# A change to a kernel

A Trainium2 kernel in raw Bass. Each change is traced through the code before it is run; then its result is given, and at the end why.

## The inputs

From the reference program:

~~~python
D_MODEL = 2048
BATCH = 1
SEQ = 512
DEPTH = 1
DEC_BATCH = 8
DEC_SEQ = 1
PAST_LEN = 2048
PAGE_SIZE = 128
D_ATT = D_MODEL // 2
D_LRU = D_MODEL - D_ATT
HEAD_DIM = 128
N_ATT_HEADS = D_ATT // HEAD_DIM
N_LRU_BLOCKS = 8
LRU_BLOCK = D_LRU // N_LRU_BLOCKS
CONV_W = 4
LRU_C = 8.0
D_FF = 4 * D_MODEL
Q_BLOCK = 128
D_IN_COLS = 3 * D_ATT + N_ATT_HEADS + 2 * D_LRU
EPS = 1e-6
NEG_INF = -1e30
kernel_name = 'hymba_rglru_fox_decode_step'
~~~

The reference program's inputs, by name, type and shape:

~~~text
x_prompt: float32 [1, 512, 2048]
x_sample: float32 [8, 1, 2048]
cache_k: float32 [1, 160, 128, 8, 128]
cache_v: float32 [1, 160, 128, 8, 128]
cache_logf: float32 [1, 160, 128, 8]
state_conv: float32 [1, 8, 3, 1024]
state_h: float32 [1, 8, 1024]
page_table: int32 [8, 16]
g_mix: float32 [1, 2048]
w_in: float32 [1, 2048, 5128]
b_f: float32 [1, 8]
w_conv: float32 [1, 4, 1024]
b_conv: float32 [1, 1024]
w_gate_a: float32 [1, 8, 128, 128]
b_gate_a: float32 [1, 1024]
w_gate_x: float32 [1, 8, 128, 128]
b_gate_x: float32 [1, 1024]
lru_lambda: float32 [1, 1024]
g_att_out: float32 [1, 1024]
g_lru_out: float32 [1, 1024]
w_out: float32 [1, 2048, 2048]
g_ffn: float32 [1, 2048]
w_up: float32 [1, 2048, 8192]
w_down: float32 [1, 8192, 2048]
g_final: float32 [2048]
~~~

## The kernel

This version passes the check below. Parts that the changes do not touch are left out, as marked.

~~~python
from contextlib import ExitStack
import concourse.bass as bass
from concourse import mybir
F32 = mybir.dt.float32
F32R = mybir.dt.float32r
I32 = mybir.dt.int32
U32 = mybir.dt.uint32
ALU = mybir.AluOpType
ACT = mybir.ActivationFunctionType
AX = mybir.AxisListType
P = 128
EPS = 1e-6
NEG = -1e30
LRU_C = 8.0
def hymba_step(nc, x_prompt, x_sample, cache_k, cache_v, cache_logf, state_conv, state_h, page_table,
               g_mix, w_in, b_f, w_conv, b_conv, w_gate_a, b_gate_a, w_gate_x, b_gate_x, lru_lambda,
               g_att_out, g_lru_out, w_out, g_ffn, w_up, w_down, g_final,
               y_prompt, y_sample, new_k_p, new_v_p, new_f_p, new_conv_p, new_h_p,
               new_k_s, new_v_s, new_f_s, new_conv_s, new_h_s):
    SEQ, D = x_prompt.shape[1], x_prompt.shape[2]
    NB = x_sample.shape[0]
# ... lines 22 to 24 left out
    KD = D // P
    NH, HD = cache_k.shape[3], cache_k.shape[4]
    DA = NH * HD
    NL = (D - DA) // P
    NPG = page_table.shape[1]
    FF = w_up.shape[2]
    CW = w_conv.shape[1]
    TT = SEQ // P
    SCALE = float(HD) ** -0.5
    CH = 8
    CF = 4
    NC = FF // P // CF
# ... lines 37 to 53 left out
    PROD = 7
    UPS, DOWNS = PROD * CF // 2, KD // 2
    OPS = UPS + DOWNS
    SLOT = tuple(i % 3 for i in range(UPS)) + (2, 0, 1, 2, 1, 0, 1, 2)
# ... lines 58 to 65 left out
    R_GATT, R_GLRU = R_LAM + NL, R_LAM + 2 * NL
    R_GMIX = R_GLRU + NL
    R_GFFN, R_GFIN = R_GMIX + KD, R_GMIX + 2 * KD
    assert R_GFIN + KD == P
    xT_spill = nc.dram_tensor("xT_spill", [P, KD, T], F32, kind="Internal").ap()
    with ExitStack() as ctx:
# ... lines 72 to 95 left out
        PRM = sb("PRM", [P, P])
# ... lines 97 to 114 left out
        XT = sb("XT", [P, TT, D], scope=first_scope)
        XS = sb("XS", [NB, D], scope=first_scope)
# ... lines 117 to 170 left out
        NMS = sb("NMS", [P, TT], scope=mix_scope)
        SUMS = sb("SUMS", [P, TT], scope=mix_scope)
# ... lines 173 to 193 left out
        RK = sb("RK", [P, TT + 1], scope=ffn_scope)
# ... lines 195 to 206 left out
        YT = sb("YT", [P, TT, D])
        YS = sb("YS", [NB, D])
# ... lines 209 to 259 left out
        c_first, scaled_done, combined_done = sem("c_first"), sem("scaled_done"), sem("combined_done")
        d_out = [sem(f"d_out{g}") for g in range(2)]
        yn_ready, y_t, yt_ready, ys_ready, y_out = (
            sem("yn_ready"), sem("y_t"), [sem(f"yt_ready{s}") for s in range(2)], [sem(f"ys_ready{s}") for s in range(2)],
            sem("y_out"))
        inverse_done = sem("inverse_done")
        y_scaled = [sem(f"y_scaled{s}") for s in range(2)]
# ... lines 267 to 275 left out
        def op_count(c, i):
            return OPS * c - UPS + i
        def up_count(c, n):
            return UPS * (c - 1) + n
        def pair_count(c, j):
            return CF // 2 * (c - 1) + j
        def scaled_count(n, q):
            return 4 * n + q + 1
# ... lines 284 to 291 left out
        def after_21(n):
            return 5 * n + 5
        def out_count(c, n, m):
            return KD // 2 * c + 2 * n + m - 1
        XR0_LOADS = len(range(0, KD, NXR))
        def load_count(c, pos):
            b = LOADS[pos]
            base = XR0_LOADS if b == NB_RAW - 1 else 0
            if isinstance(c, int) and c == 0:
                return 16 * LOADS[10:pos + 1].count(b)
            return 16 * (base + PER_CHUNK[b] * c + (PER_DOWN[b] - PER_CHUNK[b] + LOADS[:pos + 1].count(b)))
        def slot_free(c, i):
            if isinstance(c, int) and c == 0 and i < UPS + 3:
                return tile_done, T_F + (3, 3, 4)[i - UPS]
            prev = max(n for n in range(i - OPS, i) if SLOT[n % OPS] == SLOT[i])
            if prev < 0:
                return down_done, KD * (c - 1) + 2 * (prev + OPS - UPS + 1)
            if prev >= UPS:
                return down_done, KD * c + 2 * (prev - UPS + 1)
            return up_done, up_count(c, prev + 1)
        def op_block(i):
            if i >= UPS:
                return DOWN_BLOCK[i - UPS]
            return BLOCKS[i // PROD][(0, 1, 1, 3, 2, 3, 0)[i % PROD]]
        def op_load(i):
            return 10 + i - UPS if i >= UPS else 5 * (i // PROD) + {0: 0, 3: 3, 6: 4}[i % PROD]
        half = [slice(0, HT), slice(HT, T)]
        E0 = KD - 4
        TOKENS = [slice(0, 2 * P), slice(2 * P, T)]
        def split_tile(e):
            return E0 + e % 4, e // 4
# ... lines 323 to 329 stand in the diff
        def pair_view(pair):
            return PS[:, 2 * pair:2 * pair + 2, 0:HT]
        S_AT = [(4, 0), (4, 128), (5, 0), (6, 0)]
        P_AT = [0, 128, 384, 768]
        PT_BANK = [(4, 0), (5, 0), (6, 0), (6, 256)]
        PT_AT = [0, 512, 896, 1152]
        VALUES_AT = {(1, 21): 0, (2, 21): 4, (3, 21): 8}
        OLDER_AT = {(0, 21): 12}
        MT_PS, MAX_PS = PS[0:NH, 6, P:2 * P], PS[:, 6, 2 * P:2 * P + NH]
        MT_LAST, MAX_LAST = PS[0:NH, 4, 3 * P:4 * P], PS[:, 5, 3 * P:3 * P + NH]
        GATE_ROWS = PS[:, :, :].rearrange("p b n -> p (b n)")[:, 5 * 512 - HT:5 * 512 - HT + 2 * T]
        GATE_PARTS = ((0, slice(0, HT)), (0, slice(HT, T)), (1, slice(0, 512 - HT)), (1, slice(512 - HT, T)))
        VO = PS[:, 7, 0:2 * HD]
        VO_COLS = PS[:, 7, 2 * HD:2 * HD + NH]
        mrg = [qcur[:, 64 * n:64 * n + 64].rearrange("p (h b) -> p h b", h=NH) for n in range(8)]
        merge_e = qcur[:, 5 * 64:7 * 64]
        block = ctx.enter_context(nc.Block())
        @block.sync
        def _(sp):
            def load_unit(n, half, src, peeled=False):
                slot, w = at(n, half)
                if not peeled:
                    sp.wait_ge(lo_done, 2 * w + slot - 1)
                for part in range(2):
                    load_part(slot, src, part)
            def load_part(slot, src, part):
                raw = RAW[:, slot, :].rearrange("p (k c) -> p k c", c=src.shape[2])
                n = src.shape[1] // 2
                ks = slice(part * n, (part + 1) * n)
                sp.dma_start(raw[:, ks, :], src[:, ks, :]).then_inc(raw_full[slot], 16)
            def cols(view, c):
# ... lines 361 to 370 left out
            load_unit(0, 0, cols(w_in_v, 0), True)
            load_unit(1, 0, cols(w_in_v, P), True)
            load_unit(2, 0, cols(w_in_v, 2 * P))
# ... lines 374 to 382 left out
            load_unit(3, 0, cols(w_in_v, 3 * P))
            with sp.Fori(1, NH // 2 - 1) as j:
                load_unit(2, j, cols(w_in_v, P * (2 * j + 2)))
                load_unit(3, j, cols(w_in_v, P * (2 * j + 3)))
            load_unit(U_L, 0, cols(w_in_v, DA))
            load_unit(U_L + 1, 0, cols(w_in_v, 2 * DA))
# ... lines 389 to 394 left out
            def out_cols(u):
                rows = slice(NH, KD) if u < CH else slice(0, NH)
                c = P * out_tile(u % CH, 0)
                return w_out_v[:, rows, c:c + 2 * P]
            def step(i, head, prev, nxt, older=True):
# ... lines 400 to 403 left out
                for q in range(4):
# ... lines 405 to 408 left out
                    if head:
                        src = [lambda: cols(w_in_v, COL_X + P * i), lambda: cols(w_in_v, COL_G + P * i),
                               lambda: cols(w_in_v, DA + P * (i + 1)) if nxt else out_cols(0),
                               lambda: cols(w_in_v, 2 * DA + P * (i + 1)) if nxt else out_cols(1)][q]()
# ... lines 413 to 470 left out
            for n in range(CF):
                load_unit(U_F + n, 0, cols(w_up_v, P * n))
# ... lines 473 to 478 left out
                return f_lo, op_count(c, i) + 1
            def sums_of(c, j, n):
                return f_sum, 4 * pair_count(c, j) + n
            def up_block(c, j, r, after):
                ks, m = ((slice(0, KB), 0), (slice(0, KB), 1), (slice(KB, KD), 1), (slice(KB, KD), 0), (slice(KB, KD), 1))[r]
                block(c, 5 * j + r, lambda: w_up_v[:, ks, bass.ds(P * (CF * c + 2 * j + m), P)], after)
            def up_blocks(c):
                up_block(c, 0, 0, lo_of(c - 1, UPS + 4))
                up_block(c, 0, 1, lo_of(c - 1, UPS + 6))
                up_block(c, 0, 2, lo_of(c - 1, UPS + 5))
                up_block(c, 0, 3, lo_of(c - 1, UPS + 7))
                up_block(c, 1, 1, lo_of(c - 1, UPS + 5))
                up_block(c, 1, 2, lo_of(c - 1, UPS + 5))
                up_block(c, 0, 4, sums_of(c, 0, 3))
                up_block(c, 1, 0, lo_of(c, 4))
                up_block(c, 1, 3, lo_of(c, 6))
                up_block(c, 1, 4, sums_of(c, 1, 3))
            def down_blocks(c):
                if isinstance(c, int) and c == 0:
                    after = [(lo_done, U_F + 3), (lo_done, U_F + 4), (lo_done, U_F + 4), (lo_done, U_F + 4)]
                else:
                    after = [lo_of(c, 5), sums_of(c, 0, 4), lo_of(c, PROD + 5), lo_of(c, PROD + 6)]
                after += [lo_of(c, UPS + 2), lo_of(c, UPS + 1), lo_of(c, UPS + 3), lo_of(c, UPS)]
                for d in range(DOWNS):
                    block(c, 10 + d, lambda: w_down_v[one(c), :, :, 2 * P * d:2 * P * (d + 1)].rearrange("a p k c -> p (a k) c"), after[d])
            down_blocks(0)
            with sp.Fori(1, NC) as c:
# ... lines 506 to 517 stand in the diff
            sp.wait_ge(k_out, NH * 16)
            sp.wait_ge(v_out, NH * 16)
        @block.gpsimd
        def _(pool):
            pool.memset(ident[:, :], 0.0).then_inc(consts_ready, 1)
            pool.memset(ones[:, :], 1.0).then_inc(consts_ready, 1)
            pool.memset(maskneg[:, :].bitcast(F32), 0.0).then_inc(consts_ready, 1)
            pool.wait_ge(consts_ready, 3)
            pool.affine_select(out=ident_r[:, :], in_=ident_r[:, :], compare_op=ALU.not_equal, fill=1.0, base=0,
                               pattern=[[-1, P]], channel_multiplier=1).then_inc(consts_ready, 1)
            pool.affine_select(out=maskneg[:, :], in_=maskneg[:, :], compare_op=ALU.is_ge, fill=NEG, base=0,
                               pattern=[[-1, P]], channel_multiplier=1).then_inc(consts_ready, 1)
            pool.wait_ge(x_t, KD)
            pool.wait_ge(xs_t, 1)
            pool.wait_ge(ss0_ready, 1)
            pool.affine_select(out=low[:, :], in_=ones[:, :], compare_op=ALU.is_gt, fill=0.0, base=0,
                               pattern=[[-1, P]], channel_multiplier=1).then_inc(masks_ready, 1)
            pool.affine_select(out=tri[:, :], in_=ones[:, :], compare_op=ALU.is_ge, fill=0.0, base=0,
                               pattern=[[1, P]], channel_multiplier=-1).then_inc(masks_ready, 1)
            later_v = later[:, :].rearrange("p (b n) -> p b n", b=NB)
            pool.wait_ge(masks_ready, 2)
            pool.affine_select(out=later_v, in_=low[:, :].rearrange("p (b n) -> p b n", b=NB), compare_op=ALU.is_gt,
                               fill=0.0, base=NPG, pattern=[[NPG, NB], [0, NPG]], channel_multiplier=-1)\
                .then_inc(masks_ready, 1)
            pool.dma_start(IDX[:, :], page_table.rearrange("b (n a) -> (b n) a", a=1).bitcast(U32)).then_inc(gather_in, 16)
            pool.wait_ge(gather_in, 16)
            pool.indirect_dma_start(LG[:, :, :].rearrange("p k h -> p (k h)"), None,
                                    cache_logf[0].rearrange("g k h -> g (k h)"),
# ... lines 546 to 607 left out
            pool.wait_ge(up_done, UPS * (NC - 1))
# ... lines 609 to 613 left out
        def _(act):
# ... lines 615 to 624 left out
            def root(g, dst, banks, tiles):
                act.wait_ge(ss_done, g)
                nc.scalar.activation(dst.rearrange("p (a t) -> p a t", a=2), PS[:, banks:banks + 2, 0:HT],
                                     ACT.Sqrt, scale=1.0 / (P * tiles), bias=EPS).then_inc(root_ready, 1)
            def head_hi(k):
                nc.scalar.activation(XH[:, k, 0:T if k >= NH else SEQ], A[:, k, 0:T if k >= NH else SEQ], ACT.Copy,
                                     scale=PRM[:, R_GATT + k:R_GATT + k + 1]).then_inc(xh_ready, 1)
# ... lines 632 to 709 left out
            nc.scalar.activation(FT[:, :, :], PS[:, 6, 0:TT * NH].rearrange("p (j h) -> p j h", j=TT), ACT.Copy,
                                 scale=-1.0 / SCALE).then_inc(cum_ready, 1)
# ... lines 712 to 721 left out
            def gates(h, next_hi, broadcast_query):
# ... lines 723 to 728 left out
                nc.scalar.activation(PT[:, 0:T], PR[:, 0:T], ACT.Tanh, scale=CPOS[:, one(h)])
                nc.scalar.activation(PR[:, 0:T], PR[:, 0:T], ACT.Exp, scale=CNEG[:, one(h)]).then_inc(decay_done, 1)
# ... lines 731 to 737 left out
            def softmax(h):
                act.wait_ge(nm_ready, h + 1)
                for t in range(TT):
                    bank, c = S_AT[t]
                    n = (t + 1) * P
                    ins = nc.scalar.activation(PR[:, P_AT[t]:P_AT[t] + n], PS[:, bank, c:c + n], ACT.Exp,
                                               scale=SCALE, bias=NMS[:, t:t + 1], accum_out=SUMS[:, t:t + 1])
# ... lines 745 to 765 left out
            def step(i, head, prev, older=True, final=False):
                def broadcast_query():
                    if head:
# ... lines 769 to 771 left out
                        nc.scalar.activation(QB[:, :].rearrange("p (a n) -> p a n", a=2), PS[:, 4:6, :], ACT.Copy,
                                             scale=SCALE).then_inc(qb_ready, 1)
# ... lines 774 to 866 left out
            head_square(7)
            act.wait_ge(att_ready, NH)
            for k in range(4):
                head_hi(k)
                head_square(NH + k)
            lru_out(3)
            out_hi(5)
            for k in range(4, NH):
                head_hi(k)
                head_square(NH + k)
            lru_out(4)
            out_hi(6)
            act.wait_ge(merge_sub, 1)
            nc.scalar.activation(merge_e[:, :], merge_e[:, :], ACT.Exp).then_inc(merge_exp, 1)
            values_out(NB - 1)
            values_in_place(NB - 1)
            lru_out(5)
            out_hi(7)
            root(1, RSL, 4, NL)
            act.wait_ge(merged, 1)
            nc.scalar.activation(XH[:, 0:NH, SEQ:T], MG, ACT.Copy).then_inc(sample_hi, 1)
            root(2, RSA, 6, NH)
            lru_out(6)
            out_hi(8)
            act.wait_ge(tail_t, 1)
            nc.scalar.activation(KROW.rearrange("p (a n) -> p a n", a=2), PS[0:NB, 4:6, :], ACT.Copy)
            nc.scalar.activation(VROW.rearrange("p (a n) -> p a n", a=2), PS[0:NB, 6:8, :], ACT.Copy).then_inc(tail_ready, 1)
# ... lines 894 to 900 stand in the diff
                nc.scalar.activation(XH[:, k, :], A[:, k, :], ACT.Copy,
                                     scale=PRM[:, R_GFFN + k:R_GFFN + k + 1]).then_inc(xh_ready, 1)
            for u in range(CH):
                if u < CH - 1:
                    out_hi(CH + u + 2)
                for a in (2 * u, 2 * u + 1):
                    act.wait_ge(x_final, a + 1)
                    act.wait_ge(acc_used, a + 1)
                    nc.scalar.activation(SQ[:, a % 2, :], A[:, OUT_ORDER[a], :], ACT.Square).then_inc(acc_sq, 1)
                    if a < NH:
                        ffn_hi(OUT_ORDER[a])
            act.wait_ge(tile_done, T_F)
            for a in range(NH, KD):
                ffn_hi(OUT_ORDER[a])
            def ring_hi(c, i):
                act.wait_ge(*slot_free(c, i))
                b = op_block(i)
                if i < UPS and i % PROD in (1, 2, 4, 5):
                    act.wait_ge(f_sum, 4 * pair_count(c, i // PROD) + {1: 1, 2: 2, 4: 3, 5: 4}[i % PROD])
                else:
                    act.wait_ge(f_raw[b], load_count(c, op_load(i)))
                nc.scalar.activation(RING_H[SLOT[i]], RB[b], ACT.Copy).then_inc(f_hi, 1)
            def squares(n, sl):
                nc.scalar.activation(hf[:, n, sl], hf[:, n, sl], ACT.Square)
                act.drain()
                nc.scalar.activation(HH[:, n, sl], hf[:, n, sl], ACT.Copy).then_inc(h_ready, 1)
            def hidden(c, j, q):
                m, s = QUARTERS[q]
                act.wait_ge(scaled_done, scaled_count(pair_count(c, j), q))
# ... lines 930 to 947 left out
            def down(c, first=False):
                if not first:
                    hidden(c, 1, 3)
                for d in range(DOWNS - 1):
                    ring_hi(c, UPS + d + 1)
                    if d == DOWNS - 2:
# ... lines 954 to 958 left out
            def combined_hi(g):
                act.wait_ge(t_raw, g + 1)
                ks = slice(4 * g, 4 * g + 4)
                for n, s in enumerate((1.0, -1.0, -1.0)):
                    nc.scalar.activation(TH[n][:, ks, :], TF[n][:, ks, :], ACT.Copy, scale=s).then_inc(t_hi, 1)
            for n in range(CF):
# ... lines 965 to 968 left out
                if n == CF - 1:
                    ring_hi(0, UPS)
# ... lines 971 to 974 left out
                squares(n, slice(0, T))
# ... lines 976 to 978 left out
            with act.Fori(1, NC - 1) as c:
# ... lines 980 to 982 left out
            for j in range(2):
                up_pair(NC - 1, j)
            hidden(NC - 1, 1, 3)
            def y_rows(k):
                act.wait_ge(y_t, k + 3)
                nc.scalar.activation(YT[:, :, k * P:(k + 1) * P], PS[:, 4 + k % 2, :].rearrange("p (j f) -> p j f", j=TT), ACT.Copy)\
                    .then_inc(yt_ready[k % 2], 1)
            def ys_rows(k):
                bank = 6 + k % 4 // 2
                act.wait_ge(y_t, k + 4)
                nc.scalar.activation(YS[:, k * P:(k + 2) * P], PS[0:NB, bank, 0:2 * P], ACT.Copy).then_inc(ys_ready[bank - 6], 1)
            def y_split(e):
                t, h = split_tile(e)
                act.wait_ge(y_t, E0 + 2 + e + 1)
                nc.scalar.activation(YT[:, 2 * h:2 * h + 2, t * P:(t + 1) * P],
                                     PS[:, 4, 2 * P * h:2 * P * (h + 1)].rearrange("p (j f) -> p j f", j=2), ACT.Copy)\
                    .then_inc(yt_ready[0], 1)
            def ys_split(t):
                bank = 6 + t % 4 // 2
                act.wait_ge(y_t, E0 + 2 + 4 + t - E0 + 2)
                nc.scalar.activation(YS[:, t * P:(t + 2) * P], PS[0:NB, bank, 0:2 * P], ACT.Copy).then_inc(ys_ready[bank - 6], 1)
            def square_split(e):
                t, h = split_tile(e)
                act.wait_ge(d_out[0], added(e))
# ... lines 1007 to 1009 left out
                nc.scalar.activation(GA[:, e % 2, TOKENS[h]], A[:, t, TOKENS[h]], ACT.Copy, scale=PRM[:, R_GFIN + t:R_GFIN + t + 1])\
                    .then_inc(yn_ready, 1)
            for k in range(E0):
                if k % 2 == 0 and k < E0 - 2:
                    ring_hi(NC - 1, UPS + k // 2 + 1)
                square_out(k)
                act.wait_ge(y_t, k + 1)
                nc.scalar.activation(GA[:, k % 2, :], A[:, k, :], ACT.Copy, scale=PRM[:, R_GFIN + k:R_GFIN + k + 1])\
                    .then_inc(yn_ready, 1)
                if k % 2 == 0 and k:
                    y_rows(k - 2)
                if k % 4 == 3:
                    ys_rows(k - 3)
                if k % 4 == 1 and k > 1:
                    ys_rows(k - 3)
                if k in (E0 - 3, E0 - 2):
                    ring_hi(NC - 1, UPS + k - E0 + DOWNS + 1)
            square_split(0)
            y_rows(E0 - 2)
            square_split(1)
            ys_rows(E0 - 2)
            square_split(2)
            y_split(0)
            square_split(3)
            square_split(4)
            y_split(2)
            act.wait_ge(ms_read, 4)
            nc.scalar.activation(RK[:, 0:2], MS[:, 0:2], ACT.Sqrt).then_inc(root_ready, 1)
            square_split(5)
            square_split(6)
            y_split(4)
            square_split(7)
            ys_split(E0)
            y_split(6)
            act.wait_ge(ms_read, 5)
            nc.scalar.activation(RK[:, 2:], MS[:, 2:], ACT.Sqrt).then_inc(root_ready, 1)
            ys_split(E0 + 2)
# ... lines 1047 to 1054 stand in the diff
            def split_lo(n, half):
                slot, w = at(n, half)
                dve.wait_ge(hi_done, 2 * w + slot + 1)
                V.tensor_tensor(WL[slot][:, :], RAW[:, slot, :], WH[slot][:, :].bitcast(F32), ALU.subtract)\
                    .then_inc(lo_done, 1)
            def tile_wait(n, half):
                slot, w = at(n, half)
                dve.wait_ge(tile_done, 2 * w + slot + 1)
                return slot
            def inverse(y, m):
                V.reciprocal(y, y)
                dve.drain()
                V.tensor_tensor(m, m, y, ALU.mult)
                dve.drain()
                V.scalar_tensor_tensor(m, m, -0.5, y, ALU.mult, ALU.mult)
                dve.drain()
                return V.scalar_tensor_tensor(y, m, 1.5, y, ALU.add, ALU.mult)
            def inverse_root(g, y, m, banks, tiles):
                dve.wait_ge(root_ready, g)
                V.tensor_scalar(m.rearrange("p (a t) -> p a t", a=2), PS[:, banks:banks + 2, 0:HT], 1.0 / (P * tiles), EPS,
                                ALU.mult, ALU.add).then_inc(ms_read, 1)
                return inverse(y, m)
            def head_lo(k):
                dve.wait_ge(xh_ready, KD + (k + NH) % KD + 1)
                w = T if k >= NH else SEQ
                V.scalar_tensor_tensor(XL[:, k, 0:w], A[:, k, 0:w], PRM[:, R_GATT + k:R_GATT + k + 1],
                                       XH[:, k, 0:w].bitcast(F32), ALU.mult, ALU.subtract).then_inc(xl_ready, 1)
            V.memset(BF[:, :], 0.0)
# ... lines 1083 to 1093 left out
            V.tensor_scalar(MS0[:, :], MS0[:, :], 1.0 / D, EPS, ALU.mult, ALU.add).then_inc(ms0_ready, 1)
# ... lines 1095 to 1447 left out
            def ring_lo(c, i):
                dve.wait_ge(f_hi, op_count(c, i) + 1)
                V.tensor_tensor(RING_L[SLOT[i]], RB[op_block(i)], RING_H[SLOT[i]].bitcast(F32), ALU.subtract).then_inc(f_lo, 1)
# ... lines 1451 to 1473 left out
            def combine(c, j, dst, src, bank, products_done):
                dve.wait_ge(up_done, up_count(c, PROD * j + products_done))
                V.tensor_tensor(dst, src, PS[:, bank, 0:HT], ALU.add).then_inc(combined_done, 1)
            def quarter(j, m, s):
                return hf[:, 2 * j + m, half[s]]
            def scaled_quarter(j, q, src=None):
                m, s = QUARTERS[q]
                dst = quarter(j, m, s)
                V.scalar_tensor_tensor(dst, dst if src is None else src, 0.0, RS[:, half[s]], ALU.min if m else ALU.max,
                                       ALU.mult).then_inc(scaled_done, 1)
# ... lines 1484 to 1490 left out
            def up_pair(c, j):
# ... lines 1492 to 1494 left out
                else:
                    add_rows(c - 1, DOWNS - 1, 1)
                ring_lo(c, g + 2)
                if j:
                    quarter_lo(c, j - 1, 2)
                ring_lo(c, g + 3)
# ... lines 1501 to 1505 left out
                ring_lo(c, g + 4)
                combine(c, j, quarter(j, 0, 1), quarter(j, 1, 0), 2, 3)
                sum_4(c, j)
                ring_lo(c, g + 5)
                quarter_11(c, j)
                ring_lo(c, g + 6)
                dve.wait_ge(combined_done, after_5(n))
# ... lines 1513 to 1515 left out
                ring_lo(c, g + 7)
# ... lines 1517 to 1519 left out
                dve.wait_ge(combined_done, after_6(n))
# ... lines 1521 to 1523 left out
                if j == 0:
                    ring_lo(c, g + 8)
                    sum_2(c, 1)
                quarter_lo(c, j, 1)
            def add_rows(c, d, m, pair=None):
                pair = (2 if d % 2 == 0 else 0) + m if pair is None else pair
                dve.wait_ge(down_done, KD * c + 2 * d + m + 1)
                rows = A[:, 2 * d + m, :].rearrange("p (a t) -> p a t", a=2)
                V.tensor_tensor(rows, rows, pair_view(pair), ALU.add).then_inc(d_out[pair // 2], 1)
            def down(c, first=False):
# ... lines 1534 to 1537 left out
                for d in range(DOWNS):
                    if d:
                        add_rows(c, d - 1, 0)
                        add_rows(c, d - 1, 1)
                    if d < DOWNS - 1:
                        ring_lo(c, UPS + d + 1)
# ... lines 1544 to 1549 left out
                    if d == DOWNS - 2:
                        sum_1(c + 1, 0)
                        ring_lo(c + 1, 0)
                    if d == DOWNS - 1:
                        ring_lo(c + 1, 1)
                    if d == DOWNS - 1:
                        add_rows(c, d, 0)
# ... lines 1557 to 1574 left out
            def combined_lo(g, sets=(0, 1, 2)):
                ks = slice(4 * g, 4 * g + 4)
# ... lines 1577 to 1598 left out
            def tile_lo(n):
                hidden_lo(0, n, slice(0, T), n + 1)
# ... lines 1601 to 1613 left out
            ring_lo(0, UPS)
# ... lines 1615 to 1618 left out
            combined_lo(1, (2,))
            down(0, True)
            with dve.Fori(1, NC - 1) as c:
                for j in range(2):
                    up_pair(c, j)
                down(c)
            for j in range(2):
                up_pair(NC - 1, j)
            last_quarter(NC - 1, 1)
            quarter_lo(NC - 1, 1, 2)
            quarter_lo(NC - 1, 1, 3)
            def y_rows(k):
                dve.wait_ge(y_t, k + 3)
                V.tensor_copy(YT[:, :, k * P:(k + 1) * P], PS[:, 5, :].rearrange("p (j f) -> p j f", j=TT)).then_inc(yt_ready[1], 1)
            def y_split(e):
                t, h = split_tile(e)
                dve.wait_ge(y_t, E0 + 2 + e + 1)
                V.tensor_copy(YT[:, 2 * h:2 * h + 2, t * P:(t + 1) * P],
                              PS[:, 5, 2 * P * h:2 * P * (h + 1)].rearrange("p (j f) -> p j f", j=2)).then_inc(yt_ready[1], 1)
            def add_split(e):
                t, h = split_tile(e)
                dve.wait_ge(down_done, KD * (NC - 1) + E0 + e + 1)
                V.tensor_tensor(A[:, t, half[h]], A[:, t, half[h]], PS[:, split_bank(e), 0:HT], ALU.add).then_inc(d_out[0], 1)
            def scaled_rows(j, cols):
                V.tensor_scalar(YT[:, j, cols], YT[:, j, cols], RK[:, j:j + 1], None, ALU.mult).then_inc(y_scaled[1], 1)
            left, right = slice(0, D // 2), slice(D // 2, D)
            V.memset(MS[:, :], 1.0)
# ... lines 1646 to 1656 stand in the diff
            add_split(2)
            y_split(1)
            add_split(3)
            add_split(4)
            dve.wait_ge(ss_done, 4)
            V.tensor_scalar(MS[:, 0:2], PS[:, 7, 2 * P:2 * P + 2], 1.0 / D, EPS, ALU.mult, ALU.add).then_inc(ms_read, 1)
            y_split(3)
            dve.wait_ge(root_ready, 4)
            inverse(RK[:, 0:2], MS[:, 0:2]).then_inc(inverse_done, 1)
            add_split(5)
            dve.wait_ge(inverse_done, 2)
            dve.wait_ge(yt_ready[0], E0 // 2 + 2)
            dve.wait_ge(yt_ready[1], E0 // 2 + 2)
            scaled_rows(0, left)
            add_split(6)
            scaled_rows(0, right)
            y_split(5)
# ... lines 1674 to 1693 stand in the diff
            def products(xh, xl, wh, wl, dsts, kts, insert={}, first=True, last=True, ready=None):
                for n, k in enumerate(kts):
                    if ready and n in ready:
                        pe.wait_ge(*ready[n])
                    for x in (xh, xl):
                        for c in range(2):
                            mm(dsts[c], wh(k), x[:, k, c * HT:(c + 1) * HT], start=first and n == 0 and x is xh, stop=False)
                    for f in insert.get(2 * n, ()):
                        f()
                    for c in range(2):
                        ins = mm(dsts[c], wl(k), xh[:, k, c * HT:(c + 1) * HT], start=False, stop=last and n == len(kts) - 1)
                    if n < len(kts) - 1:
                        for f in insert.get(2 * n + 1, ()):
                            f()
                return ins
            def unit(n, half, tile, tile_half, insert={}, kts=range(KD), first=True, last=True, ready=None, halves=False):
                slot, w = at(n, half)
                pair, tw = at(tile, tile_half)
                if halves:
                    pe.wait_ge(part_lo, 1)
                    ready = {KD // 2: (lo_done, 2 * w + slot + 1)}
                if first:
                    if not halves:
                        pe.wait_ge(lo_done, 2 * w + slot + 1)
                    if not (isinstance(tw, int) and tw == 0):
                        pe.wait_ge(tile_out[pair], tw)
                ins = products(XH, XL, lambda k: WH[slot][:, k * P:(k + 1) * P], lambda k: WL[slot][:, k * P:(k + 1) * P],
                               [PS[:, 2 * pair + c, 0:HT] for c in range(2)], kts, insert, first, last, ready)
# ... lines 1722 to 1726 left out
            def out_products(u, m, kts, insert={}, ready=None):
# ... lines 1728 to 1730 left out
                if kts[0] == k0:
                    pe.wait_ge(tile_out[pair], tw)
                last = kts[-1] == k0 + NH - 1
                ins = products(XH, XL, lambda k: WH[slot][:, (2 * (k - k0) + m) * P:(2 * (k - k0) + m + 1) * P],
                               lambda k: WL[slot][:, (2 * (k - k0) + m) * P:(2 * (k - k0) + m + 1) * P],
                               [PS[:, 2 * pair + c, 0:HT] for c in range(2)], kts, insert, kts[0] == k0, last, ready)
# ... lines 1737 to 1744 left out
            def unit_pair(n, kts, base, first=True, last=True, lag=3):
                for t in range(len(kts) + lag):
                    for m, i in ((n, t), (n + 1, t - lag)):
                        if 0 <= i < len(kts):
                            unit(m, 0, m, 0, kts=[kts[i]], ready={0: (xl_ready, base + kts[i] + 1)},
                                 first=first and i == 0, last=last and i == len(kts) - 1)
# ... lines 1751 to 1932 left out
            def step(i, head, prev, older=True, final=False):
# ... lines 1934 to 1989 left out
                for q in range(4):
                    insert = {n: places(q, n) for n in range(2 * KD)}
                    if final and q == 3:
                        unit(U_L + q, 2 * i, U_L + q, 2 * i, insert, kts=range(NH, KD), last=False).then_inc(xn_freed, 1)
                        for f in insert[KD - 1]:
                            f()
                        unit(U_L + q, 2 * i, U_L + q, 2 * i, {n - KD: f for n, f in insert.items() if n >= KD},
                             kts=range(0, NH), first=False)
# ... lines 1998 to 2047 left out
            for n in range(CF):
                if n == 0:
                    unit(U_F, 0, T_F, 0, {21: [residual_sums]}, kts=OUT_ORDER, ready={a: (xl_ready, 2 * KD + a + 1) for a in range(KD)})
                else:
                    unit(U_F + n, 0, T_F + n, 0)
            FIRST, SECOND = slice(0, HT), slice(HT, T)
# ... lines 2054 to 2057 left out
            def up_pair(c, j):
                n = pair_count(c, j)
                for q in range(PROD):
# ... lines 2061 to 2066 left out
                    if q == 0:
                        if j == 0:
                            pe.wait_ge(d_out[0], out_count(c, 0, 0))
                        else:
                            pe.wait_ge(scaled_done, scaled_count(n - 1, 0))
                    if j == 0 and q == 2:
                        pe.wait_ge(d_out[0], out_count(c, 0, 1))
                    if j and q == 1:
                        pe.wait_ge(combined_done, after_12(n - 1))
                    if j and q == 2:
                        pe.wait_ge(combined_done, after_21(n - 1))
                    if q == 3:
                        pe.wait_ge(c_first, n + 1)
                    if q == 4:
                        pe.wait_ge(combined_done, after_6(n))
                    if q == 5:
                        pe.wait_ge(combined_done, after_5(n))
                    if q == 6:
                        pe.wait_ge(combined_done, after_22(n))
                    dst = PS[:, BANK[q], 0:HT]
                    for k in range(KB):
                        w = slice(k * P, (k + 1) * P)
# ... lines 2089 to 2092 left out
            def down_tile(c, d, m, pair, kts, rows={}):
                i = UPS + d
                wh, wl = RING_H[SLOT[i]], RING_L[SLOT[i]]
                return products(HH, HL, lambda k: wh[:, (2 * k + m) * P:(2 * k + m + 1) * P], lambda k: wl[:, (2 * k + m) * P:(2 * k + m + 1) * P],
                                [PS[:, 2 * pair + c2, 0:HT] for c2 in range(2)], kts, insert=rows, first=kts[0] == 0, last=kts[-1] == CF - 1)
# ... lines 2098 to 2100 left out
                else:
                    pe.wait_ge(hl_ready, CF + 2 * CF * (c - 1) + (4, 4, 7, 8)[k])
            def down(c):
                for d in range(DOWNS):
                    pe.wait_ge(f_lo, op_count(c, UPS + d) + 1)
                    pairs = (2, 3) if d % 2 == 0 else (0, 1)
                    if isinstance(c, int) and c == 0 and d == 0:
                        pe.wait_ge(ms_read, 3)
                    if isinstance(c, int) and c == 0 and d == 1:
                        for p in range(2):
                            pe.wait_ge(tile_out[p], (T_F + CF - p + 1) // 2)
                    elif d == 1:
                        pe.wait_ge(scaled_done, scaled_count(2 * c - 1, 0))
                        pe.wait_ge(combined_done, after_21(2 * c - 1))
                    if d == 0:
                        if not (isinstance(c, int) and c == 0):
                            pe.wait_ge(d_out[1], out_count(c, 0, 1))
                        for kts in ([0, 1], [2], [3]):
                            for k in kts:
                                hidden_wait(c, k)
                            for m in range(2):
                                ins = down_tile(c, d, m, pairs[m], kts)
                                if kts == [3]:
                                    ins.then_inc(down_done, 1)
                    else:
                        for m in range(2):
                            if d > 1:
                                pe.wait_ge(d_out[pairs[m] // 2], out_count(c, d // 2, m))
                            down_tile(c, d, m, pairs[m], range(CF)).then_inc(down_done, 1)
            def y_rows(j, n):
                bank = 6 + n // 2
                pe.wait_ge(yn_ready, 4 * j + n + 1)
                if not (isinstance(j, int) and 4 * j + n < 2):
                    pe.wait_ge(yt_ready[n % 2], 2 * j + n // 2)
                if n % 2 == 0 and not (isinstance(j, int) and j == 0):
                    pe.wait_ge(ys_ready[bank - 6], j)
                tr(PS[0:NB, bank, (n % 2) * P:(n % 2 + 1) * P], GA[:, n % 2, SEQ:T], ident[:, :])
                for t in range(TT):
                    ins = tr(PS[:, 4 + n % 2, t * P:(t + 1) * P], GA[:, n % 2, t * P:(t + 1) * P], ident[:, :])
                ins.then_inc(y_t, 1)
            down(0)
            for j in range(2):
                up_pair(1, j)
            down(1)
            with pe.Fori(2, NC - 1) as c:
                for j in range(2):
                    up_pair(c, j)
                down(c)
            for j in range(2):
                up_pair(NC - 1, j)
# ... lines 2151 to 2172 stand in the diff
                for t in tiles:
                    ins = mm(dst[:, t:t + 1], src[:, t * P:(t + 1) * P], ones[:, 0:1], start=first and t == tiles[0], stop=not first,
                             skip_group_check=True)
                if TT - 1 in tiles:
                    ins = mm(dst[0:NB, TT:TT + 1], src[:, SEQ:T], ones[:, 0:1], start=False, stop=not first, skip_group_check=True)
                return ins
            def y_split(e):
                t, h = split_tile(e)
                bank = 6 + t % 4 // 2
                pe.wait_ge(yn_ready, E0 + e + 1)
                pe.wait_ge(yt_ready[e % 2], E0 // 2 + e // 2)
                if h:
                    if t % 2 == 0:
                        pe.wait_ge(ys_ready[bank - 6], E0 // 4)
                    tr(PS[0:NB, bank, (t % 2) * P:(t % 2 + 1) * P], GA[:, e % 2, SEQ:T], ident[:, :])
                for j in (2 * h, 2 * h + 1):
                    ins = tr(PS[:, 4 + e % 2, j * P:(j + 1) * P], GA[:, e % 2, j * P:(j + 1) * P], ident[:, :])
                ins.then_inc(y_t, 1)
            def half_sums():
                pe.wait_ge(ys_ready[1], E0 // 4)
                pe.wait_ge(acc_used, KD + E0 + 5)
                token_sums(ACC[:, :], (0, 1), PS[:, 7, 2 * P:2 * P + 2], True)
                pe.wait_ge(acc_sq, KD + E0 + 4)
                token_sums(SQ[:, 1, :], (0, 1), PS[:, 7, 2 * P:2 * P + 2], False).then_inc(ss_done, 1)
            def split_products(e, insert):
                t, h = split_tile(e)
                i = UPS + t // 2
                pe.wait_ge(f_lo, op_count(c, i) + 1)
                pe.wait_ge(d_out[0], added(e - 4) if e >= 4 else added(-2 if e % 2 == 0 else -1))
                dst = PS[:, split_bank(e), 0:HT]
                for k in range(CF):
                    w = slice((2 * k + t % 2) * P, (2 * k + t % 2 + 1) * P)
# ... lines 2205 to 2210 left out
            split_products(0, {1: [lambda: y_rows(E0 // 4 - 1, 2)]})
            split_products(1, {1: [lambda: y_rows(E0 // 4 - 1, 3)]})
            for e in range(2, 8):
                split_products(e, {1: [lambda: y_split(e - 2)], 0: [half_sums] if e == 5 else []})
            pe.wait_ge(ms_read, 4)
            y_split(6)
            pe.wait_ge(d_out[0], added(7))
# ... lines 2218 to 2221 left out
            y_split(7)
# ... lines 2223 to 2225 left out
def kernel(**inputs):
# ... lines 2227 to 2230 left out
    B, S, D = a['x_prompt'].shape
    NB, S1 = a['x_sample'].shape[:2]
    L, _, _, H, HD = a['cache_k'].shape
    CW1, DL = a['state_conv'].shape[2:]
    outs = [(B, S, D), (NB, S1, D),
# ... lines 2236 to 2243 left out
~~~

## The check

Each version is built for the chip and then run in the instruction-level simulator with its race detector on. The run must end, and the outputs must be finite and agree with the reference within bounds. A version can fail by a data race, a semaphore race, a deadlock, NaN or inf, wrong values, a read of memory that it has not written, or a refusal by the build. The simulator fills memory that was never written with NaN and refuses most reads of bytes that still belong to an earlier tile.

## Change 1, to the kernel above

~~~diff
--- before.py
+++ after.py
@@ -323,7 +323,7 @@
         def split_bank(e):
             return (0, 2, 1, 3)[e % 4]
         def added(e):
-            return KD // 2 * (NC - 1) + E0 + e + 1
+            return KD // 2 * (NC - 1) + E0 - 2 + e + 1
         QUARTERS = ((0, 0), (1, 1), (0, 1), (1, 0))
         def x_rows(j, c):
             return A[:, 4 * c:4 * c + 4, j * P:(j + 1) * P]
@@ -506,12 +506,9 @@
                 up_blocks(c)
                 down_blocks(c)
             left, right = slice(0, D // 2), slice(D // 2, D)
-            for j, cols, engine, done in ((0, left, 1, 1), (0, right, 1, 2), (1, left, 1, 3), (1, right, 1, 4),
-                                          (2, left, 1, 5), (3, left, 0, 1), (2, right, 1, 6), (3, right, 0, 2)):
-                sp.wait_ge(y_scaled[engine], done)
+            for j, cols, done in ((0, left, 1), (0, right, 2), (1, left, 3), (1, right, 4), (2, left, 5), (3, right, 6), (2, right, 7)):
+                sp.wait_ge(y_scaled[1], done)
                 sp.dma_start(y_prompt[0, j * P:(j + 1) * P, cols], YT[:, j, cols]).then_inc(y_out, 16)
-            sp.wait_ge(y_scaled[1], 7)
-            sp.dma_start(y_sample[:, 0, :], YS[:, :]).then_inc(y_out, 16)
             sp.wait_ge(y_out, (2 * TT + 1) * 16)
             sp.wait_ge(logf_out, 2 * 16)
             sp.wait_ge(tail_out, 7 * 16)
@@ -894,7 +891,7 @@
             lru_out(7)
             out_hi(9)
             def square_out(k):
-                act.wait_ge(d_out[0], KD // 2 * (NC - 1) + k + 1)
+                act.wait_ge(d_out[1 if k < 2 else 0], KD // 2 * (NC - 1) + k - (0 if k < 2 else 2) + 1)
                 act.wait_ge(acc_used, KD + k + 1)
                 nc.scalar.activation(SQ[:, k % 2, :], A[:, k, :], ACT.Square).then_inc(acc_sq, 1)
             def ffn_hi(k):
@@ -1047,8 +1044,12 @@
             act.wait_ge(yt_ready[0], E0 // 2 + 4)
             act.wait_ge(yt_ready[1], E0 // 2 + 4)
             act.wait_ge(inverse_done, 3)
-            for cols in (slice(0, D // 2), slice(D // 2, D)):
-                nc.scalar.activation(YT[:, 3, cols], YT[:, 3, cols], ACT.Copy, scale=RK[:, 3:4]).then_inc(y_scaled[0], 1)
+            nc.scalar.activation(YT[:, 3, 0:D // 2], YT[:, 3, 0:D // 2], ACT.Copy, scale=RK[:, 3:4]).then_inc(y_scaled[0], 1)
+            act.wait_ge(y_scaled[0], 1)
+            act.dma_start(y_prompt[0, 3 * P:4 * P, 0:D // 2], YT[:, 3, 0:D // 2]).then_inc(y_out, 16)
+            nc.scalar.activation(YS[:, :], YS[:, :], ACT.Copy, scale=RK[0:NB, TT:TT + 1]).then_inc(y_scaled[0], 1)
+            act.wait_ge(y_scaled[0], 2)
+            act.dma_start(y_sample[:, 0, :], YS[:, :]).then_inc(y_out, 16)
         @block.vector
         def _(dve):
             V = nc.vector
@@ -1646,11 +1647,13 @@
             for k in range(E0):
                 if k % 2 == 0 and k < E0 - 2:
                     ring_lo(NC - 1, UPS + k // 2 + 1)
-                if k % 2 and k > 1:
+                if k % 2 and 1 < k < E0 - 1:
                     y_rows(k - 2)
-                add_rows(NC - 1, k // 2, k % 2, k % 2)
-                if k in (E0 - 3, E0 - 2):
-                    ring_lo(NC - 1, UPS + k - E0 + DOWNS + 1)
+                add_rows(NC - 1, k // 2, k % 2, 2 + k if k < 2 else k % 2)
+                if k == E0 - 3:
+                    ring_lo(NC - 1, UPS + DOWNS - 2)
+            y_rows(E0 - 3)
+            ring_lo(NC - 1, UPS + DOWNS - 1)
             add_split(0)
             y_rows(E0 - 1)
             add_split(1)
@@ -1674,20 +1677,18 @@
             add_split(7)
             scaled_rows(1, left)
             scaled_rows(1, right)
-            y_split(7)
             dve.wait_ge(ss_done, 5)
             V.tensor_scalar(MS[:, 2:TT], PS[:, 0, 2:TT], 1.0 / D, EPS, ALU.mult, ALU.add)
             V.tensor_scalar(MS[0:NB, TT:TT + 1], PS[0:NB, 0, TT:TT + 1], 1.0 / D, EPS, ALU.mult, ALU.add).then_inc(ms_read, 1)
+            y_split(7)
             dve.wait_ge(root_ready, 5)
             inverse(RK[:, 2:], MS[:, 2:]).then_inc(inverse_done, 1)
             dve.wait_ge(inverse_done, 3)
             dve.wait_ge(yt_ready[0], E0 // 2 + 4)
             dve.wait_ge(yt_ready[1], E0 // 2 + 4)
             scaled_rows(2, left)
+            scaled_rows(3, right)
             scaled_rows(2, right)
-            dve.wait_ge(ys_ready[0], KD // 4)
-            dve.wait_ge(ys_ready[1], KD // 4)
-            V.tensor_scalar(YS[:, :], YS[:, :], RK[0:NB, TT:TT + 1], None, ALU.mult).then_inc(y_scaled[1], 1)
         @block.tensor
         def _(pe):
             mm = nc.tensor.matmul
@@ -2151,22 +2152,25 @@
             pe.wait_ge(ms_read, 3)
             pe.sem_inc(y_t, 2)
             c = NC - 1
-            pe.wait_ge(scaled_done, scaled_count(2 * c - 1, 0))
-            pe.wait_ge(combined_done, after_21(2 * c - 1))
-            pe.wait_ge(d_out[0], out_count(c, 0, 1))
             pe.wait_ge(d_out[1], out_count(c, 0, 1))
             pe.wait_ge(f_lo, op_count(c, UPS) + 1)
             for kts in ([0, 1], [2], [3]):
                 for k in kts:
                     hidden_wait(c, k)
                 for m in range(2):
-                    ins = down_tile(c, 0, m, m, kts)
+                    ins = down_tile(c, 0, m, 2 + m, kts)
                     if kts == [3]:
                         ins.then_inc(down_done, 1)
+            pe.wait_ge(scaled_done, scaled_count(2 * c - 1, 0))
+            pe.wait_ge(combined_done, after_21(2 * c - 1))
+            pe.wait_ge(d_out[0], out_count(c, 0, 1))
             for t in range(2, E0):
                 if t % 2 == 0:
                     pe.wait_ge(f_lo, op_count(c, UPS + t // 2) + 1)
-                pe.wait_ge(d_out[0], out_count(c, t // 2, t % 2))
+                if t == 2:
+                    pe.wait_ge(d_out[1], out_count(c + 1, 0, 0))
+                if t >= 4:
+                    pe.wait_ge(d_out[0], added(t - 2 - E0))
                 down_tile(c, t // 2, t % 2, t % 2, range(CF),
                           {2: [lambda: y_rows((t - 2) // 4, (t - 2) % 4)]}).then_inc(down_done, 1)
             def token_sums(src, tiles, dst, first):
~~~

### Trace

1. The diff, hunk by hunk.
 - `added(e)`: the `d_out[0]` target for the split tiles drops by 2.
 - sync: seven `y_prompt` stores, all gated by `y_scaled[1]` 1 to 7; the `y_sample` store leaves this queue; `y_out` target unchanged.
 - `square_out`: rows 0 and 1 of `A` wait on `d_out[1]`, later rows on `d_out[0]` less 2.
 - ScalarE tail: scales the left half of `YT[:,3]` and all of `YS`, and issues two stores itself.
 - VectorE loop: `add_rows` for k = 0, 1 uses pairs 2, 3 (banks 4 to 7); `y_rows(E0-3)` and the last `ring_lo` move after the loop.
 - VectorE tail: `y_split(7)` moves, `scaled_rows(3, right)` is added, and the `YS` scaling with its `ys_ready` waits is removed.
 - TensorE: tiles 0 and 1 of the last chunk go to pairs 2, 3; waits on `scaled_done`, `combined_done` and `d_out[0]` move after them; t = 2 waits on `d_out[1]`; t >= 4 waits on `added(t - 2 - E0)`.

2. Constants. D = 2048 gives KD = 16, DOWNS = 8, E0 = 12. FF = 8192 gives NC = 8192/128/4 = 16, so the last chunk is 15. `out_count(c, n, m)` is 8c + 2n + m - 1.

3. Base counts of `d_out`. In `add_rows`, `pair = (2 if d % 2 == 0 else 0) + m`, and the increment goes to `d_out[pair // 2]`. Each chunk has four even d and four odd d, two rows each: 8 increments on each semaphore. Chunks 0 to 14 therefore leave both at 120. Cross-check: in `down`, d = 2, m = 0 waits `d_out[1]` >= 8c + 1, which is the first even row of chunk c over a base of 8c. The passing waits agree with this base. The `add_rows(c - 1, DOWNS - 1, 1)` in `up_pair` has d = 7, so it falls on `d_out[0]`.

4. Last chunk, VectorE. k = 0 passes pair 2 and k = 1 passes pair 3, so `d_out[1]` goes to 121 and 122. k = 2 to 11 use pairs 0 and 1, so `d_out[0]` goes from 121 to 130. `add_split` increments only `d_out[0]`, 131 to 138. No printed instruction after k = 1 increments `d_out[1]`.

5. `added(0)` is 120 + 12 - 2 + 0 + 1 = 131, the first split add. `added(-2)` is 129 (row 10) and `added(-1)` is 130 (row 11). At t = 4, `added(-10)` is 121, row 2, the previous user of pair 0; at t = 11, `added(-3)` is 128, row 9. These close. `square_out(0)` waits `d_out[1]` >= 121, `square_out(1)` 122, and `square_out(2)` `d_out[0]` >= 121. These close too.

6. TensorE tiles 0 and 1. `pe.wait_ge(d_out[1], out_count(c, 0, 1))` is 120: the last adds from banks 4 to 7 in chunk 14 are done. This is the wait that `down` uses for its d = 0 in those same pairs. `BANK` is left out, but the steady loop runs d = 0 in pairs 2, 3 before the `scaled_done` and `combined_done` waits, which sit at d = 1 in `down`, and the new order matches. The moved wait `d_out[0] >= out_count(15, 0, 1)` = 120 is met by chunk 14's adds, whose final one is in `up_pair(15, 0)`.

7. TensorE, t = 2. The new line is `pe.wait_ge(d_out[1], out_count(c + 1, 0, 0))`, with `c = NC - 1` = 15 set just above. The target is 8*16 + 0 + 0 - 1 = 127. Can `d_out[1]` reach 127? By step 4 its final value is 122. The target counts a full chunk minus one, seven rows through pairs 2, 3, whereas this chunk sends only two rows there. The gap is 5 for any NC: 8(NC - 1) + 2 against 8NC - 1.

8. Could later work close the gap? TensorE is stopped before the t = 2 products. VectorE finishes k = 0 and 1, then k = 2 waits in `add_rows` for `down_done` >= 16*15 + 2*1 + 0 + 1 = 243, which only the t = 2 tile supplies. Tiles 0 and 1 supply 241 and 242. ScalarE then stops at `square_out(2)`, needing `d_out[0]` >= 121. In any case, every remaining VectorE add targets `d_out[0]`. The left-out VectorE lines, lines 1557 to 1574 among them, sit before the last chunk's own loop, and step 3 fixes the count up to there through the existing `out_count` waits. Hence TensorE waits for ever.

9. Purpose of the wait: `y_rows(0, 0)`, inserted at t = 2, transposes into banks 6 and 4, which tiles 1 and 0 just used. Row 1's add must precede the bank 6 write, which corresponds to 122. So some wait is meaningful here, but the value 127 is not 122.

10. Remaining places. VectorE `y_rows(9)` now follows k = 11: it needs `y_t` >= 12. With the manual `sem_inc` of 2, this is the tenth transposed row, j = 2, n = 1, inserted at t = 11; tile 11 is issued whole by then, so no cycle.

11. Sync's tail: `scaled_rows` order is (0,left), (0,right), (1,left), (1,right), (2,left), (3,right), (2,right), matching counts 1 to 7. Stores total 7 plus 2 from ScalarE, 9 * 16 against `(2 * TT + 1) * 16`. This closes.

12. ScalarE tail: the two halves of `YT[:,3]` are written by different engines on disjoint columns; both wait on `yt_ready` and `inverse_done` 3. `YS` is written by ScalarE's `ys_split`, and `y_scaled[0]` >= 1 is awaited from a later ScalarE instruction before `YS` is rescaled. The Trainium skill describes ScalarE's queue as strict FIFO, so that later completion follows the earlier writes. `act.dma_start` is a legal issuer, and each store follows a wait on its producer.

13. `y_split(7)` after the `MS` reads: it needs `y_t` from TensorE's `y_split(7)`; lines 2218 to 2225 are partly left out, so its order against the sums is not judged. It lies beyond the stop anyway.

14. Ranking: the t = 2 wait is met on every schedule, before all the tail work, and no increment exists to satisfy it. The earlier rerouting raises no conflict in the printed lines. The forecast is a hang in the last chunk, with TensorE at `d_out[1]` >= 127 and the semaphore at 122.

Verdict before the run: it deadlocks (chance of passing: 3 in 100).

### Result

The version deadlocked.

~~~text
DeadlockException: Deadlock detected!
simulate(): machine quiescent with 52 timeline(s) still parked — deadlock:
  core 0 I-13904: parked on SemWait { wait: SyncWait { sync_type: semaphore, id: 244, ant_name: Some("d_out1"), wait_mode: sem_ge_imm, wait_value: Some(127), wait_reg: None }, receive_overhead_ns: 29 }
  core 0 I-13922
~~~

## Trying a fix

Step 7 found it: the message, cut after `I-13922`, parks `I-13904` on `d_out1` for 127, TensorE's `out_count(c + 1, 0, 0)`, while steps 4 and 9 give a final 122. The wait must ask for row 1's add, `out_count(c, 1, 1)`, to keep bank 6 protected.

~~~diff
--- before.py
+++ after.py
@@ -2169,5 +2169,5 @@
                     pe.wait_ge(f_lo, op_count(c, UPS + t // 2) + 1)
                 if t == 2:
-                    pe.wait_ge(d_out[1], out_count(c + 1, 0, 0))
+                    pe.wait_ge(d_out[1], out_count(c, 1, 1))
                 if t >= 4:
                     pe.wait_ge(d_out[0], added(t - 2 - E0))
~~~

The new target is 8*15 + 2 + 1 - 1 = 122. VectorE reaches it from tiles 0 and 1 alone, so no cycle remains at t = 2, and both adds out of banks 4 to 7 precede the transposes. The other printed `d_out` targets close. The remaining risk is a fault that the stop hid: the moved `y_split(7)` against the left-out final sums, or the ScalarE scaling of `YS`. Neither shows a conflict in the printed lines. Chance of passing: 87 in 100.

The patched version passed the check.

The run confirms that the target 122 ends the deadlock and that no further fault shows in the check; nothing ran on a chip. The patch cures the fault and keeps the change. "The wait must ask for row 1's add" is right for bank 6, but the wait need not stand before tile 2: its products write banks 0 and 1, so the products ahead of the inserted `y_rows(0, 0)` need no order after row 1's add.

## Why change 1 failed

A `wait_ge` can pass only if its target lies within the increments that can come before it; this follows from the code's arithmetic. Before the change, tiles 0 and 1 used banks 0 to 3, so the wait for `out_count(c, 0, 1)` on `d_out[1]` already freed banks 4 to 7 for the transposes. A chip would hang too: the Trainium skill on debugging hangs lists unsatisfiable semaphore waits as a cause (not run).

The trace in hindsight. The forecast was right. Step 7 decided it, with the counts of steps 3 and 4, and the message confirms the semaphore and the awaited 127. It does not print the semaphore's count; that the count reaches 122 is borne out by the patched run.

Step 9 found the meaningful value, and the patched version waits for exactly that at `t == 2`. `yn_ready` 1 alone would follow only row 0's add.

Step 6 left `BANK` unseen and relied on the order in `down`; step 13 left the order of `y_split(7)` against the sums open. Step 12 inferred completion order from ScalarE's strict FIFO queue. The patched version keeps all of these lines and passes, which settles them for the simulator only. The trace named no second fault.

To carry over. When a change reroutes some tiles from one semaphore to another, recount, for every wait on either of them, the value that the semaphore can reach without anything held back by that wait, the peeled last chunk included. A helper call such as `out_count(c + 1, ...)` that assumes a full chunk's increments does not fit where the chunk makes fewer.
